# A change to a kernel

A Trainium2 kernel in Tile. Each change is traced through the code before it is run; then its result is given, and at the end why.

## The inputs

From the reference program:

~~~python
D_MODEL = 1024
BATCH = 1
SEQ = 512
DEPTH = 2
CHUNK = 64
Q_BLOCK = 128
A_WIDTH = D_MODEL // 2
CONV_WIDTH = 31
B_WIDTH = D_MODEL // 2
LRU_BLOCKS = 8
LRU_BLOCK_DIM = B_WIDTH // LRU_BLOCKS
LRU_CONV_WIDTH = 4
LRU_C = 8.0
IN_WIDTH = 2 * A_WIDTH + 2 * B_WIDTH
DIFF_HEADS = D_MODEL // 128
DIFF_HEAD_DIM = 64
DIFF_V_DIM = 2 * DIFF_HEAD_DIM
QK_WIDTH = DIFF_HEADS * 2 * DIFF_HEAD_DIM
V_WIDTH = DIFF_HEADS * DIFF_V_DIM
ROPE_THETA = 10000.0
D_FF = ((8 * D_MODEL // 3 + 255) // 256) * 256
LN_EPS = 1e-5
DN_ALPHA = (2 * DEPTH) ** 0.25
DN_BETA = (8 * DEPTH) ** -0.25
N_EVEN = (DEPTH + 1) // 2
N_ODD = DEPTH // 2
NEG_INF = -1e30
HEAD_DIM = 64
H_SB = 4
H_FOX = 4
H_MLA = 4
H_DIL = 4
N_HEADS_OUT = H_SB + H_FOX + H_MLA + H_DIL
D_MIX = N_HEADS_OUT * HEAD_DIM
MLA_Q_LORA = 256
MLA_KV_LORA = 128
MLA_NOPE = 64
MLA_ROPE = 32
MLA_V = HEAD_DIM
DIL_BRANCHES = ((128, 1), (512, 4), (2048, 16))
N_BR = len(DIL_BRANCHES)
N_SB = 3 * H_SB * HEAD_DIM
N_GROUPS = 4
TOP_K = 2
def setup_inputs(seed=0):
    out = dict(first_inputs(seed))
    for name, value in second_inputs(seed + 1).items():
        if name != "x":
            out[name + "_2"] = value
    return out
def setup_inputs(seed=0):
    import zlib
    import numpy as np
    out = dict(_drawn_inputs(seed))
    spreads = {}
    factors = {'even_b_in': 3.58,
     'even_conv_b': 4.077,
     'even_cnorm_g': 5.371,
     'even_cnorm_b': 6.999,
     'even_lru_conv_b': 3.647,
     'even_b_a': 42.303,
     'even_b_x': 33.098,
     'odd_subln_g': 5.683,
     'b_forget_2': 8.0,
     'g_cq_2': 8.0,
     'g_ckv_2': 5.064,
     'g_head_2': 3.994,
     'b_group_2': 23.966,
     'b_expert_2': 8.0}
    for name, (base, spread) in spreads.items():
        noise = np.random.default_rng([zlib.crc32(name.encode()), seed]).standard_normal(out[name].shape)
        drawn = base * np.exp(spread * noise) if base else spread * noise
        out[name] = __import__('jax').numpy.asarray(drawn.astype(out[name].dtype))
    for name, factor in factors.items():
        out[name] = (out[name] * factor).astype(out[name].dtype)
    return out
~~~

## The kernel

This version passes the check below. Parts that the changes do not touch are left out, as marked.

~~~python
import math
from types import SimpleNamespace
from functools import partial
from itertools import cycle
from contextlib import ExitStack, contextmanager, nullcontext
import numpy as np
import concourse.bass as bass
import concourse.tile as tile
from concourse import mybir
from concourse._compat import with_exitstack
F32 = mybir.dt.float32
F32R = mybir.dt.float32r
BF16 = mybir.dt.bfloat16
I32 = mybir.dt.int32
AF = mybir.ActivationFunctionType
ALU = mybir.AluOpType
AX = mybir.AxisListType.X
PSUM = bass.MemoryType.PSUM
DRAM = bass.MemoryType.DRAM
P = 128
T = 512
NT = T // P
D = 1024
KD = D // P
DFF = 2816
ALPHA = math.sqrt(2.0)
LN_EPS = 1e-5
LAMBDA_INIT = 0.8 - 0.6 * math.exp(-0.3)
NEG = -1e30
NE = 16
# ... lines 31 to 36 stand in the diff
DBUF = 24
HELD = 4
PTAPS = 10
L0ORDER = (0, 4, 5, 1, 6, 7, 2, 3)
MIX = dict(mm=2, s=2, t=2, o=2)
DIFF = dict(mm=2, s=2, t=2, o=2)
_COLS = {}
def _cols_layout():
# ... lines 45 to 53 left out
NCOLS = _cols_layout()
_CF = {}
def _consts():
    parts = []
    at = 0
# ... lines 59 to 66 left out
    add("ident", np.eye(P))
# ... lines 68 to 79 left out
    add("iota", np.tile(f[None, :], (P, 1)))
    add("iota_p", p[:, None])
    add("hval", np.tile(np.arange(8)[None, :], (P, 1)))
# ... lines 83 to 86 left out
    c0 = _CF["iota"]
# ... lines 88 to 101 left out
    return np.concatenate(parts, axis=1)
CONSTS = _consts()
class _Net:
    def __init__(self, ctx, tc, a, out):
# ... lines 106 to 116 left out
        self.xs = [self.keep.tile([P, D], F32, name=f"x{i}") for i in range(NT)]
# ... lines 118 to 122 left out
    def load_constants(self):
        nc = self.nc
        self.cols = self.const.tile([P, NCOLS], F32, name="cols")
        nc.scalar.dma_start(self.cols, self.a["cols"])
# ... lines 127 to 130 left out
        nc.vector.tensor_copy(self.identb, self.c("ident"))
        self.ident = self.c("ident")
# ... lines 133 to 150 left out
    def c(self, name):
        o, n = _CF[name]
        return self.cf[:, o:o + n]
# ... lines 154 to 157 left out
    def col(self, name, i=0):
        o = _COLS[name] + i
        return self.cols[:, o:o + 1]
    def uid(self, s):
        self.n += 1
        return f"{s}_{self.n}"
    def banks(self, **bufs):
        free = iter(range(8))
        self.bank = {tag: cycle([next(free) for _ in range(n)]) for tag, n in bufs.items()}
    def ps(self, tag):
        return self.psum.tile([P, T], F32, tag=f"bank{next(self.bank[tag])}", name=self.uid(tag))
    def sm(self, shape, dtype=F32, tag=None, bufs=None):
        tag = tag or "sm" + "x".join(map(str, shape)) + str(dtype)[-4:]
        return self.small.tile(shape, dtype, tag=tag, name=self.uid("sm"), bufs=bufs)
    def split(self, hi, lo, x, eng=None):
        ins = self.nc.scalar.activation(hi, x, AF.Copy)
        self.last_lo = (eng or self.nc.vector).tensor_sub(lo, x, hi)
        return ins
# ... lines 176 to 179 left out
    def ring_tiles(self, pool, raws, parts):
        self.raws = self.raws + [pool.tile([P, 2048], F32, name=self.uid("raw")) for _ in range(raws)]
        self.parts = self.parts + [tuple(pool.tile([P, 2048], F32R, name=self.uid("wpart")) for _ in range(2))
                                   for _ in range(parts)]
        self.at = [0, 0]
    @contextmanager
    def ring_order(self, order, pool=None):
        parts = self.parts
        more = [tuple(pool.tile([P, 2048], F32R, name=self.uid("wmore")) for _ in range(2))] if pool else []
        self.parts, self.at[1] = [(parts + more)[n] for n in order], 0
        yield
        self.parts, self.at[1] = parts, 0
    def after_norm(self, wait=True):
        return self.tc.issue_after(self.ln_end.ins) if wait and self.ln_end else nullcontext()
    def weights(self, ap, kk, meanwhile=None, wait=False, pieces=1):
# ... lines 195 to 198 left out
        pieces = 4 if meanwhile else pieces
        for i in range(pieces):
            cs = slice(i * n // pieces, (i + 1) * n // pieces)
            if meanwhile:
                meanwhile(i)
            self.nc.sync.dma_start(raw[:, cs], ap[:, cs])
            with self.after_norm(wait):
                self.split(hi[:, cs], lo[:, cs], raw[:, cs])
# ... lines 207 to 213 left out
    def stationary(self, w, xT, cols, ps=None, toks=slice(0, T)):
        ps = self.ps("mm") if ps is None else ps
        for k in range(KD):
            self.mm3(ps[:, toks], [t[:, k, cols] for t in w], [t[:, k, toks] for t in xT],
                     k == 0, k == KD - 1)
        return ps
    def stationary_group(self, items, xT, between=(), tags=("mm",) * 4):
        out = [self.ps(t) for _, t in zip(items, tags)]
        for toks in [slice(0, 256), slice(256, T)] if between else [slice(0, T)]:
            for n, (o, (w, cols)) in enumerate(zip(out, items)):
                if between and toks.start == 0 and 1 <= n <= 2:
                    between[n - 1]()
                self.stationary(w, xT, cols, o, toks)
        return out
    def first_group(self, items, xT, rows):
        turn0, turn1, gain = self.late_ln(rows, on_pool=True)
        with self.tc.manual_schedule(engines={self.nc.tensor.engine}):
# ... lines 231 to 233 left out
    def project(self, hT, chunks, kts, scale, tile_major):
        nc = self.nc
        for half in range(2):
# ... lines 237 to 242 left out
            last = half == 1 and tile_major
            order = [(w, i) for i in range(NT) for w in ws] if last else [(w, i) for w in ws for i in range(NT)]
            for (w, k0, kk), i in order:
                if ps[i] is None:
# ... lines 247 to 250 left out
                if k0 + kk == kts:
                    nc.vector.scalar_tensor_tensor(self.xs[i][:, cs], self.xs[i][:, cs], scale, ps[i],
                                                   op0=ALU.mult, op1=ALU.add)
                    if last:
# ... lines 255 to 271 left out
    def ln_rows(self, li, t):
        self.nc.sync.dma_start(t, self.a["rows"][li:li + 1].to_broadcast([P, 2, D]))
        return t[:, 0], t[:, 1]
    def rsqrt(self, v, n):
        self.last_rsqrt = self.nc.gpsimd.tensor_tensor(v, v, self.half[:, :n], op=ALU.pow)
    def ln_scale(self, src, eps):
        nc = self.nc
        st = self.sm([P, 2, 6])
        for h in range(2):
            nc.vector.bn_stats(st[:, h], src[h])
        mv = self.sm([P, 2])
        nc.vector.bn_aggr(mv, st)
# ... lines 284 to 295 left out
    def ln_turned(self, i, li, bufs, bank="s"):
        nc = self.nc
        xT = self.xT
        for h in range(2):
            ps = self.ps(bank)
            for f in range(4):
                nc.tensor.transpose(ps[:, f * P:(f + 1) * P], self.xs[i][:, (4 * h + f) * P:(4 * h + f + 1) * P],
                                    self.ident)
            for f in range(4):
                n, fs = 4 * h + f, slice(f * P, (f + 1) * P)
                g, b = self.col("ln_g", 8 * li + n), self.col("ln_b", 8 * li + n)
# ... lines 307 to 311 left out
            self.last_act = self.split(o[0], o[1], bufs[h].rearrange("p (f t) -> p f t", f=4))
    def finish_ln(self, gen, li, bufs, eps=LN_EPS):
        self.late_li = li
        with self.tc.manual_schedule(engines={self.nc.tensor.engine}):
            for i, *src in gen:
                self.ln_norm(i, eps, *src)
                if 1 <= i < NT - 1:
                    self.ln_turned(i - 1, li, bufs[2 * i - 2:2 * i])
    def route_norm(self, l, li, steps):
        nc = self.nc
        mm = nc.tensor.matmul
        gb = self.ln_rows(li, self.raws[1].rearrange("p (a d) -> p a d", a=2))
        turned, stats = {}, {}
        def turn(i, h):
            ps, buf = self.ps("s"), self.grab()
            for f in range(4):
                fs = slice((4 * h + f) * P, (4 * h + f + 1) * P)
                nc.tensor.transpose(ps[:, f * P:(f + 1) * P], self.xs[i][:, fs], self.ident)
# ... lines 330 to 333 left out
            turned[i, h] = buf
        def logits(i):
            z = self.ps("o")[:, :20]
            for k in range(KD):
                mm(z, lhsT=turned[i, k // 4][:, k % 4 * P:(k % 4 + 1) * P], rhs=self.route_w[:, k, :20],
                   start=k == 0, stop=k == KD - 1)
            self.drop(turned[i, 0], turned[i, 1])
# ... lines 341 to 344 left out
        def norm(i):
# ... lines 346 to 349 left out
            with self.tc.issue_after(self.last_rsqrt.ins):
                nc.gpsimd.tensor_add(x, x, gb[1])
        for i in range(NT):
# ... lines 353 to 356 left out
            if i:
                turn(i - 1, 1)
# ... lines 359 to 362 left out
            turn(i, 0)
# ... lines 364 to 366 left out
        turn(NT - 1, 1)
        logits(NT - 1)
        norm(NT - 1)
    def late_ln(self, buf, bank="s", on_pool=False):
        def turn(i):
# ... lines 372 to 374 left out
        def gain():
            g, b = self.ln_rows(self.late_li, buf)
            eng = self.nc.gpsimd if on_pool else self.nc.vector
            with self.tc.issue_after((self.last_rsqrt if on_pool else self.ln_end).ins):
# ... lines 379 to 381 left out
        return [partial(turn, i) for i in range(2)] + [gain]
    def last_ln(self, gen, g, b, eps):
        nc = self.nc
        def finish(i):
            for cs in [slice(0, D)] if i < 2 else [slice(0, T), slice(T, D)]:
# ... lines 387 to 390 left out
        with self.tc.manual_schedule(engines={nc.tensor.engine, nc.gpsimd.engine, nc.vector.engine}):
# ... lines 392 to 397 left out
    def load_xT(self, g):
        x = self.xs[g]
        self.nc.sync.dma_start(x, self.a["xT"][:, 2 * g * T:(2 * g + 2) * T])
        for h in range(2):
            self.split(self.xT[0][:, 2 * g + h], self.xT[1][:, 2 * g + h], x[:, h * T:(h + 1) * T])
    def load_x(self):
        for i in range(NT):
            self.nc.scalar.dma_start(self.xs[i], self.a["xtok"][:, i * D:(i + 1) * D])
    def ffn(self, l, li):
        nc, tc, a, xT = self.nc, self.tc, self.a, self.xT
        with tc.tile_pool(name=f"ffn{l}", bufs=1) as pool, self.ring_order(((0, 1, 2, 3), (2, 3, 0, 1))[l], pool):
            rows = pool.tile([P, 2, D], F32, name=self.uid("rows"))
            m0 = 0
            for g, n in enumerate(FG):
                hT = [pool.tile([P, n, T], F32R, tag=f"h{i}", name=self.uid("h")) for i in range(2)]
                m = 0
                while m < n:
                    first = g == 0 and m == 0
                    step = 2 if first else 1
                    items = []
                    for j in range(step):
                        w = self.weights(a["gu"][l, m0 + m + j], KD, wait=not first, pieces=1 + first)
                        items += [(w, slice(0, P)), (w, slice(P, 2 * P))]
                    ps = self.first_group(items, xT, rows) if first else self.stationary_group(items, xT)
                    for j in range(step):
                        s = pool.tile([P, T], F32, tag="silu", name=self.uid("silu"), bufs=2)
                        nc.scalar.activation(s, ps[2 * j], AF.Silu)
                        nc.vector.tensor_mul(s, s, ps[2 * j + 1])
                        self.split(hT[0][:, m + j], hT[1][:, m + j], s)
# ... lines 427 to 436 left out
                last = g == len(FG) - 1
                gen = self.project(hT, chunks, n, ALPHA if g == 0 else 1.0, last)
                if last:
                    self.finish_ln(gen, li, [rows[:, n // 2, n % 2 * T:n % 2 * T + T] for n in range(4)])
                else:
                    for _ in gen:
                        pass
                m0 += n
    def conv_lru(self, li):
        nc, tc, a, xT = self.nc, self.tc, self.a, self.xT
        with tc.tile_pool(name="l0", bufs=1) as pool:
# ... lines 448 to 450 left out
            for n, c in enumerate(L0ORDER):
# ... lines 452 to 464 left out
                if c == 7:
                    with tc.manual_schedule(engines={nc.scalar.engine}):
# ... lines 467 to 594 left out
    def diff_attention(self, li):
        nc, tc, a, xT = self.nc, self.tc, self.a, self.xT
        with tc.tile_pool(name="l1", bufs=1) as pool, self.ring_order((2, 3, 0, 1), pool):
# ... lines 598 to 603 left out
            with tc.manual_schedule(engines={nc.tensor.engine}):
# ... lines 605 to 620 left out
                turned = lambda hs: sum((self.diff_turned(heads[h], h, gcol) for h in hs), [])
# ... lines 622 to 624 left out
                last = lambda i: self.out_add(xT, range(4, 8), (14, 15), 0, 1.0, False, [i])
# ... lines 626 to 633 left out
        nc.vector.tensor_reduce(s, pr, axis=AX, op=ALU.add)
# ... lines 635 to 742 left out
        at = []
# ... lines 744 to 748 left out
        for _, _, _, f in sorted(at, key=lambda x: x[:3]):
# ... lines 750 to 761 left out
        for _ in range(4):
# ... lines 763 to 791 left out
    def mixing(self, l, li):
        nc, tc, a, xT = self.nc, self.tc, self.a, self.xT
        small = self.small
        with tc.tile_pool(name=f"mix{l}", bufs=1) as pool, tc.tile_pool(name=f"mixs{l}", bufs=4) as self.small:
# ... lines 796 to 810 left out
            with tc.manual_schedule(engines={tc.nc.tensor.engine}):
# ... lines 812 to 818 left out
                n1 = self.natural(d1)
# ... lines 820 to 851 left out
    def section(self, xT, ids, rope=False, classes=False, first=None):
# ... lines 853 to 888 left out
        for toks in [slice(0, 256), slice(256, T)] if first else [slice(0, T)]:
            for j in range(4):
                if first and toks.start == 0 and 1 <= j <= 2:
                    r.steps.append((0.8, first[j - 1]))
# ... lines 893 to 910 left out
    def exp_rows(self, s, nm, scale, n):
# ... lines 912 to 914 left out
        nc.vector.tensor_reduce(mx, r, axis=AX, op=ALU.max)
# ... lines 916 to 922 left out
    def transposed(self, p, n):
        nc = self.nc
        pt = self.ps("t")
        for c in range(n):
            nc.tensor.transpose(pt[:, c * P:(c + 1) * P], p[:, c * P:(c + 1) * P], self.ident)
        at = self.grab()
# ... lines 929 to 932 left out
        p, at, steps = {}, {}, []
        def s(n):
            p[n] = scores(*units[n])
        def t(n):
            at[n] = self.transposed(*p.pop(n))
# ... lines 938 to 946 left out
    def dilated(self, br, sec):
# ... lines 948 to 958 left out
        def end(h):
# ... lines 960 to 973 left out
        def values(h, at):
# ... lines 975 to 977 left out
            end(h)
# ... lines 979 to 994 left out
        def values2(h, i2, at):
# ... lines 996 to 1002 left out
            if i2:
                end(h)
# ... lines 1005 to 1010 left out
    def natural(self, d):
        nc = self.nc
        buf = self.dram.tile([T, 264], F32, name=self.uid("perm"))
# ... lines 1014 to 1055 left out
    def heads_tile(self, r, out=None):
        r.out = self.outs.pop(0) if out is None else out
        r.o4 = r.out[:, :1024].rearrange("p (i h c) -> p i h c", i=NT, h=4)
    def head_norm(self, o, den, out):
# ... lines 1060 to 1063 left out
        nc.vector.tensor_reduce(ss, sq, axis=AX, op=ALU.add)
        self.drop(buf)
        r = self.sm([P, NT])
        if den is not None:
            nc.vector.reciprocal(r, den)
            for _ in range(2):
# ... lines 1070 to 1072 left out
        if den is not None:
            nc.vector.tensor_mul(ss, ss, r)
        nc.vector.tensor_mul(out, o, ss.unsqueeze(2).to_broadcast([P, NT, 64]))
    def heads_transposed(self, l, g, att, oT):
        nc = self.nc
        def f(kt):
            pt = self.ps("t")
            for i in range(NT):
                c = i * 256 + kt * P
                nc.tensor.transpose(pt[:, i * P:(i + 1) * P], att.out[:, c:c + P], self.ident)
# ... lines 1083 to 1087 left out
    def out_add(self, oT, kts, ids, k0, scale, last, tiles=range(NT)):
        ps = {}
        def f(half, i, n):
# ... lines 1091 to 1095 left out
            if n == len(kts) - 1:
                x = self.xs[i][:, half * T:(half + 1) * T]
                self.nc.vector.scalar_tensor_tensor(x, x, scale, ps[0], op0=ALU.mult, op1=ALU.add)
                if last and i == NT - 1:
# ... lines 1100 to 1139 left out
    def mla_heads(self, l, mla):
# ... lines 1141 to 1143 left out
        def normed(f):
            if f == 0:
                r.cT, r.u = ([self.grab() for _ in range(3)] for _ in range(2))
# ... lines 1147 to 1150 left out
            for i in range(NT):
                nc.tensor.transpose(pt[:, i * P:(i + 1) * P], mla.mt[i][:, f * P:(f + 1) * P], self.ident)
# ... lines 1153 to 1172 left out
        def turned(i):
            for b, dst in zip(qkt[i], (r.qT, r.kT)):
                pt = self.ps("t")
                for h in range(4):
                    nc.tensor.transpose(pt[:96, h * P:(h + 1) * P], b[:, h * 96:(h + 1) * 96], self.ident)
# ... lines 1178 to 1182 left out
        for i in range(NT + 1):
            if i < NT:
                r.steps.append((1.6, partial(project, i)))
            if i:
                r.steps.append((0.9, partial(turned, i - 1)))
        return r
    def rope_rows(self, eng, i, out, x):
        n = x.shape[1]
        cm, sn = (self.c(k)[:, 16 * i:16 * i + 16].unsqueeze(1).to_broadcast([P, n, 16]) for k in ("cosm", "sinm"))
        t = [self.sm([P, n, 16]) for _ in range(4)]
# ... lines 1193 to 1199 left out
    def forget_row(self, l, mla):
        nc = self.nc
        pt = self.ps("t")
        for i in range(NT):
            nc.tensor.transpose(pt[:4, i * P:(i + 1) * P], mla.mt[i][:, 416:420], self.ident)
        bufs = [self.grab() for _ in range(3)]
        y, e, c = (b[:4] for b in bufs)
        nc.vector.tensor_scalar(y, pt[:4], self.cols[:4, _COLS["b_forget"] + l:_COLS["b_forget"] + l + 1], None,
# ... lines 1208 to 1215 left out
        mla.crow = cp = self.pool.tile([96, T], BF16, tag="cp", name=self.uid("cp"))
# ... lines 1217 to 1223 left out
    def softmax_heads(self, sec, q, k, scale, row, end):
# ... lines 1225 to 1228 left out
        def scores(h, i):
# ... lines 1230 to 1232 left out
            if row is not None:
                mm(s[:, :n], lhsT=self.mask("sel")[:96, h * P:(h + 1) * P], rhs=row.crow[:, :n], start=False, stop=False)
            mm(s[:, i * P:n], lhsT=self.identb, rhs=self.mask("m_causal"), start=False, stop=True)
            if (h, i) == (3, NT - 1):
                end()
# ... lines 1238 to 1254 left out
    def stick_breaking(self, sec):
# ... lines 1256 to 1260 left out
        def scores(u):
# ... lines 1262 to 1265 left out
            s = ss[u] = self.ps("st"[u % 2])
# ... lines 1267 to 1305 left out
            if 0 <= u - skew < len(units):
                n = NT - units[u - skew][1]
                r.steps.append((0.21 * n * (n + 1) / 2, partial(sums, u - skew)))
            if 0 <= u - skew - 1 and units[u - skew - 1][1] == 0:
                r.steps.append((0.7, partial(values, units[u - skew - 1][0])))
        return r
    def moe(self, l, li, last):
        nc, tc = self.nc, self.tc
# ... lines 1314 to 1320 stand in the diff
            more = [self.pool.tile([P, D], F32, name=self.uid("raw")) for _ in range(6)]
            self.halves += halves[2:] + more + halves[:2]
            tile_ = lambda shape, dt, name: self.pool.tile(shape, dt, name=self.uid(name))
            self.gT, self.hT = ([tile_([P, k, P], F32R, name) for _ in range(2)] for k, name in ((KD, "gT"), (4, "hT")))
            self.h, self.y = tile_([P, T], F32, "hm"), tile_([P, D], F32, "ym")
            with tc.tile_pool(name=f"route{l}", bufs=1) as rp:
                self.route(rp)
            free = self.xT
            for c in range(2):
                self.parts.append([t[:, 4 * c:4 * c + 4].rearrange("p k n -> p (k n)") for t in free])
            with tc.tile_pool(name=f"last{l}", bufs=1) as rp:
                self.last_rows = rp.tile([P, 2, D], F32, name="rows") if last else None
                self.moe_blocks(li)
        self.raws, self.parts = ring
        with tc.tile_pool(name=f"combine{l}", bufs=1) as pool:
            eps = LN_EPS / ALPHA ** 2
            if last:
                self.last_ln(self.combine(), self.last_rows[:, 0], self.last_rows[:, 1], eps)
            else:
                self.finish_ln(self.combine(), li, [pool.tile([P, T], F32, name=self.uid("turn")) for _ in range(4)], eps)
# ... lines 1341 to 1347 left out
    def moe_fetch(self, q, e=None):
        m, c = self.CHUNKS[q // 2]
        w = self.a[m][self.l, 0:1, c] if e is None else self.a[m][self.l, bass.ds(e, 1), c]
        n = q % 2 * D
        self.nc.sync.dma_start(self.halves[q], w[:, :, n:n + D].rearrange("e p n -> (e p) n"))
    def moe_split(self, q, eng=None):
        n = q % 2 * D
        self.split(*[t[:, n:n + D] for t in self.parts[q // 2]], self.halves[q], eng)
# ... lines 1356 to 1409 stand in the diff
        def replace_first(qs):
            replace(qs, b + 1, *will)
        p1, p3, py = self.ps("mm"), [self.ps("mm"), self.ps("o")], [self.ps("mm") for _ in range(2)]
        h, hT, y, gT = self.h, self.hT, self.y, self.gT
        cs = [slice(0, 256), slice(256, T)]
        pt = self.ps("t")
        def up(p, i, k, cols=slice(0, T)):
            self.mm3(p[:, cols], [t[:, k] for t in gT], [w[:, cols] for w in self.moe_part(i + k // 4, k % 4)],
                     k == 0, k == KD - 1)
        def turn(n):
            for f in (2 * n, 2 * n + 1):
                nc.tensor.transpose(pt[:, f * P:(f + 1) * P], h[:, f * P:(f + 1) * P], self.ident)
        def parts(n):
            self.split(hT[0][:, 2 * n:2 * n + 2], hT[1][:, 2 * n:2 * n + 2],
# ... lines 1424 to 1435 left out
        if last:
# ... lines 1437 to 1446 left out
        if last:
            S = self.moe_part(0, 0)[0].rearrange("p (i t) -> p i t", i=NT)
            for i in range(NT):
                nc.vector.tensor_scalar(S[:, i], self.c("iota"), self.last_tok[:, i:i + 1], None, op0=ALU.is_equal)
            add(0, 1)
        else:
            will = self.moe_turns(b)
            replace_first([0, 1])
        for k in range(KD):
            up(p3[1], 2, k, cs[1])
            if k == 5:
                turn(0)
                parts(0)
        gate(1)
# ... lines 1461 to 1467 stand in the diff
        replace([11])
        for n, ps in enumerate(turned):
            self.split(*[t[:, 4 * n:4 * n + 4] for t in gT], ps)
        down(1, 0)
        if last:
            add(4, 5)
            self.bank["mm"] = cycle((4, 5, 6, 7, 0, 1, 2, 3))
            self.ym = [[self.ps("mm") for _ in range(2)] for _ in range(NT)]
            y = [t.rearrange("p (c k) t -> p c (k t)", c=2) for t in gT]
            for c in range(2):
                down(c, 1)
                self.split(y[0][:, c], y[1][:, c], py[c])
            for c in range(2):
                for i in range(NT):
                    for n in range(2):
                        nc.tensor.matmul(self.ym[i][c], lhsT=S[:, i], rhs=y[n][:, c], start=n == 0, stop=n == 1)
            add(6, 7)
            return
        for c in range(2):
            down(c, 1)
            nc.scalar.activation(y[:, c * T:(c + 1) * T], py[c], AF.Copy)
# ... lines 1489 to 1495 stand in the diff
        t = lambda shape, dt=F32, pool=pool: pool.tile([P] + list(shape), dt, name=self.uid("rt"))
        bc = lambda x, n, shape: x.unsqueeze(n).to_broadcast([P] + list(shape))
        mm = nc.tensor.matmul
        counts = t([9, NE], BF16)
        v.memset(counts, 0.0)
        with self.tc.manual_schedule(engines={nc.sync.engine}):
            for i, qs in enumerate(((), (2, 3), (4, 5), range(6, 12))):
                nc.sync.dma_start(self.xd[i * P:(i + 1) * P, :], self.xs[i])
# ... lines 1504 to 1506 left out
        fw = bc(self.c("firstw"), 1, [20, 4])
        def first_max(x):
            m, q, mark = t([20]), t([20]), t([20, 4])
            v.tensor_reduce(m, x, axis=AX, op=ALU.max)
            v.tensor_tensor(mark, x, bc(m, 2, [20, 4]), op=ALU.is_equal)
            v.tensor_mul(mark, mark, fw)
            v.tensor_reduce(q, mark, axis=AX, op=ALU.max)
            v.tensor_tensor(mark, mark, bc(q, 2, [20, 4]), op=ALU.is_equal)
# ... lines 1515 to 1517 left out
        m1, mark, place = first_max(lg)
        og = place[:, :, 0]
        rest = t([20, 4])
        v.scalar_tensor_tensor(rest, mark, -3e38, lg, op0=ALU.mult, op1=ALU.add)
        v.tensor_mul(A[:, 0], bc(og, 3, [NT, 4, 4]), place[:, :, 1:])
        m2, _, place = first_max(rest)
        v.tensor_mul(A[:, 1], bc(og, 3, [NT, 4, 4]), place[:, :, 1:])
        A = A.rearrange("p c i g e -> p c (i g e)")
        v.tensor_add(counts[:, 4:8].rearrange("p i e -> p (i e)"), A[:, 0], A[:, 1])
        before = self.ps("mm")[:, :80]
# ... lines 1528 to 1530 left out
        before = before.rearrange("p (i e) -> p i e", e=NE)
        ge, ds, d = t([NT, 4]), t([NT, 4]), t([NT])
        v.tensor_sub(ge, lg.rearrange("p (i r) c -> p i r c", i=NT)[:, :, 0], bc(m1[:, :, 0], 2, [NT, 4]))
        v.tensor_sub(ds, m2[:, :, 1:], m1[:, :, 1:])
        v.tensor_mul(ds, ds, og)
        v.tensor_reduce(d, ds, axis=AX, op=ALU.add)
        nc.scalar.activation(ge, ge, AF.Exp)
        last = nc.scalar.activation(d, d, AF.Exp)
        with self.tc.issue_after(last.ins):
            nc.scalar.preload_act_table_set("silu_and_others")
        r0, first = t([NT]), self.y[:, :T].rearrange("p (i s) -> p i s", i=NT)
        with self.tc.manual_schedule(engines={v.engine, nc.tensor.engine}):
            v.tensor_scalar(r0, counts[:, 4:8, 0], -float(T), float(T), op0=ALU.mult, op1=ALU.add)
            v.tensor_add(r0, r0, before[:, :NT, 0])
            v.tensor_tensor(first, bc(self.c("iota"), 1, [NT, P]), bc(r0, 2, [NT, P]), op=ALU.is_equal)
            def tokens(h):
                ps = self.ps("s")
                for f in range(4):
                    fs = slice((4 * h + f) * P, (4 * h + f + 1) * P)
                    for i in range(NT):
                        mm(ps[:, f * P:(f + 1) * P], lhsT=self.xs[i][:, fs], rhs=first[:, i], start=i == 0, stop=i == NT - 1)
                return partial(self.split, *[g[:, 4 * h:4 * h + 4] for g in self.gT], ps.rearrange("p (f t) -> p f t", f=4))
            split = [tokens(0)]
            nb, end, one, st = (t([NE]) for _ in range(4))
            v.memset(one, 1.0)
            cmp = t([NE, 4])
            v.tensor_tensor(cmp, bc(before[:, NT], 2, [NE, 4]), bc(self.c("some"), 1, [NE, 4]), op=ALU.is_ge)
            v.tensor_reduce(nb, cmp, axis=AX, op=ALU.add)
# ... lines 1559 to 1564 stand in the diff
            v.tensor_mul(tmp[0], A4, bc(before[:, :NT], 1, [2, NT, NE]))
            v.tensor_mul(tmp[1].rearrange("p c i e -> p (c i) e"), A4.rearrange("p c i e -> p (c i) e"), bc(st, 1, [8, NE]))
            v.tensor_reduce(rk, tmp[0].rearrange("p c i e -> p (c i) e"), axis=AX, op=ALU.add)
            v.tensor_reduce(bs, tmp[1].rearrange("p c i e -> p (c i) e"), axis=AX, op=ALU.add)
            cmp = t([8, 3])
            v.tensor_tensor(cmp, bc(rk, 2, [8, 3]), bc(self.c("full"), 1, [8, 3]), op=ALU.is_ge)
# ... lines 1571 to 1626 stand in the diff
        buf = self.grab()
        self.route_w = buf[:, :320].rearrange("p (k e) -> p k e", k=KD)
        self.route_sum, b_route = buf[:, 320:360], buf[:, 360:380]
        nc.sync.dma_start(b_route, self.a["b_route"][l:l + 1, :].to_broadcast([P, 20]))
        for n, name in enumerate(("ln_g", "ln_b")):
            o, w = _COLS[name] + 8 * li, self.route_w[:, :, 20 * n:20 * n + 20]
            nc.sync.dma_start(w, self.a["w_route"][l].rearrange("p (k e) -> p k e", k=KD))
            nc.vector.tensor_mul(w, w, self.cols[:, o:o + KD].unsqueeze(2).to_broadcast([P, KD, 20]))
        ps = self.ps("o")[:, :40]
        for k in range(KD):
            nc.tensor.matmul(ps, lhsT=self.negones, rhs=self.route_w[:, k], start=k == 0, stop=k == KD - 1)
        nc.vector.tensor_scalar(self.route_sum[:, :20], ps[:, :20], -1.0, None, op0=ALU.mult)
        nc.vector.tensor_sub(self.route_sum[:, 20:], b_route, ps[:, 20:])
        self.halves = [self.raws[0][:, n * D:(n + 1) * D] for n in range(2)]
# ... lines 1641 to 1677 stand in the diff
    usual = dict(mm=4, s=2, t=1, o=1)
    def part(k, f, banks=usual):
        if True:
            n.banks(**banks)
            f()
            if stop == k:
                [f() for f in n.late_ln(n.ring.tile([P, 2, D], F32, name="rows"))]
    n.late_ln, late = lambda *x, **k: 3 * [lambda *x: setattr(n, 'hold', False)], n.late_ln
    if stop is not None and stop > 100:
        l = 0
        if stop > 101:
# ... lines 1689 to 1693 left out
            n.last_act = n.split(n.parts[0][0][:, :1], n.parts[0][1][:, :1], n.xs[0][:, 1:2])
# ... lines 1695 to 1719 left out
def _layout(i):
# ... lines 1721 to 1724 left out
    o["xtok"] = x.reshape(NT, P, D).transpose(1, 0, 2).reshape(P, NT * D)
# ... lines 1726 to 1743 left out
    for l in range(2):
        both = np.concatenate([i["ffn_w_gate"][l], i["ffn_w_up"][l]], axis=1)
# ... lines 1746 to 1762 left out
    both = np.concatenate([i["w_group_2"], i["w_expert_2"]], axis=2)
    o["w_route"] = np.stack([_b_chunk(w, 0, 8, 0, 20) for w in both])
    o["b_route"] = np.concatenate([i["b_group_2"], i["b_expert_2"]], axis=1)
    o["w_uqkv"] = np.stack([np.concatenate([_b_chunk(w, 0, 2, 0, 384), wk], axis=1)
                            for w, wk in zip(i["w_uq_2"], i["w_ukv_2"])])
    cols = np.zeros((P, NCOLS), np.float32)
    def put(name, v, at=0):
        v = v.reshape(-1, P).T
        cols[:, _COLS[name] + at:_COLS[name] + at + v.shape[1]] = v
# ... lines 1772 to 1785 left out
    for l in range(2):
        cols[:4, _COLS["b_forget"] + l] = i["b_forget_2"][l]
# ... lines 1788 to 1794 left out
    o["cols"] = cols
    o["rows"] = np.stack(rows).reshape(-1, 2, D)
    return {k: np.ascontiguousarray(v, np.float32) for k, v in o.items()}
def kernel(**inputs):
# ... lines 1799 to 1805 left out
    out = nc.dram_tensor("out_0_dram", (T, D), F32, kind="ExternalOutput").ap()
# ... lines 1807 to 1809 left out
    return r.results[0]["out_0_dram"].reshape(1, T, D)
~~~

## The check

Each version is built for the chip and then run in the instruction-level simulator with its race detector on. The run must end, and the outputs must be finite and agree with the reference within bounds. A version can fail by a data race, a semaphore race, a deadlock, NaN or inf, wrong values, a read of memory that it has not written, or a refusal by the build. The simulator fills memory that was never written with NaN and refuses most reads of bytes that still belong to an earlier tile. Tile gives a tile its slot at its first write; tiles of one tag take their slots in the order in which the code first writes them, while other ready work may be reordered; a deadlock over slots is found when the kernel is built.

## Change 1, to the kernel above

~~~diff
--- before.py
+++ after.py
@@ -31,6 +31,7 @@
 DE = 512
 MAXB = NE + 7
 SUREB = 8
+FIRST = MAXB + 1
 FG = (7, 7, 8)
 RAW, PARTS = 2, 3
 NBUF = 15
@@ -1314,7 +1315,7 @@
         self.xd = self.dram.tile([T, D], F32, name=self.uid("xd"))
         self.yd = self.dram.tile([2 * T, D], F32, name=self.uid("yd"))
         with tc.tile_pool(name=f"moe{l}", bufs=1) as self.pool:
-            self.xg = [self.pool.tile([P, D], F32, name=self.uid("xg")) for _ in range(2)]
+            self.xg = self.pool.tile([P, D], F32, name=self.uid("xg"))
             ring = self.raws, self.parts
             self.ring_tiles(self.pool, 1, 1)
             halves = [r[:, n * D:(n + 1) * D] for r in self.raws[1:] for n in range(2)]
@@ -1356,54 +1357,55 @@
     def moe_part(self, i, k):
         return [t[:, k * T:(k + 1) * T] for t in self.parts[i]]
     def on_sync(self, name, b):
-        o = {"expert": 0, "after": MAXB + 1, "fetch": 3 * MAXB + 3}[name] + b
+        o = {"after": 1, "fetch": 3}[name] * (FIRST + 2) + b
         return self.nc.sync.value_load(self.tab[0:1, o:o + 1], min_val=0, max_val=NE - 1)
     def moe_turns(self, b):
-        o = 2 * MAXB + 2 + b
+        o = 2 * (FIRST + 2) + b
         e = mybir.EngineType
         return (self.nc.values_load(self.tab[0:1, o:o + 1], engines=(e.Activation, e.DVE), min_val=0, max_val=1),
                 self.on_sync("fetch", b))
     def moe_gather(self, b):
-        if b < MAXB:
-            self.nc.gpsimd.indirect_dma_start(out=self.xg[b % 2], out_offset=None, in_=self.xd,
-                                              in_offset=bass.IndirectOffsetOnAxis(ap=self.gidx[:, b:b + 1], axis=0))
-    def moe_turned(self, b):
+        self.nc.gpsimd.indirect_dma_start(out=self.xg, out_offset=None, in_=self.xd,
+                                          in_offset=bass.IndirectOffsetOnAxis(ap=self.gidx[:, b:b + 1], axis=0))
+    def moe_turned(self):
         for h in range(2):
             ps = self.ps("s")
             for f in range(4):
                 self.nc.tensor.transpose(ps[:, f * P:(f + 1) * P],
-                                         self.xg[b % 2][:, (4 * h + f) * P:(4 * h + f + 1) * P], self.ident)
+                                         self.xg[:, (4 * h + f) * P:(4 * h + f + 1) * P], self.ident)
             yield ps.rearrange("p (f t) -> p f t", f=4)
     def moe_blocks(self, li):
         nc, tc = self.nc, self.tc
         with tc.manual_schedule():
-            e = self.on_sync("after", 0)
+            e = self.on_sync("after", FIRST)
             for q in range(4):
                 self.moe_fetch(q, e)
-            for b in range(MAXB - 1):
-                if b == 1:
-                    if self.last_rows is not None:
-                        self.ln_rows(li, self.last_rows)
-                    nblk = nc.values_load(self.tab[0:1, 4 * MAXB + 4:], min_val=SUREB, max_val=MAXB)
-                with (tc.If(nblk > b + 1) if b + 1 >= SUREB else nullcontext()):
-                    self.moe_block(b)
-            self.moe_block(None)
+            self.moe_block(0)
+            if self.last_rows is not None:
+                self.ln_rows(li, self.last_rows)
+            nblk = nc.values_load(self.tab[0:1, 4 * (FIRST + 2):], min_val=SUREB, max_val=MAXB)
+            def blocks(n):
+                with tc.If(nblk > MAXB - n):
+                    if n > 1:
+                        blocks(n - 1)
+                    self.moe_block(n)
+            blocks(MAXB - SUREB)
+            for b in range(MAXB - SUREB + 1, MAXB):
+                self.moe_block(b)
     def moe_block(self, b):
         nc, tc = self.nc, self.tc
-        last = b is None
-        if last:
-            e = mybir.EngineType
-            was, fetch_was = nc.values_load(self.last_turn[0:1, :], engines=(e.Activation, e.DVE), min_val=0, max_val=1), None
-        else:
-            self.moe_gather(b + 2)
-            was, fetch_was = self.moe_turns(b - 1) if b else (None, None)
+        first, last = b == 0, b == MAXB - 1
+        was, fetch_was = (None, None) if first else self.moe_turns(b - 1)
+        place = b
+        if first:
+            b = FIRST
         def replace(qs, at=b, turn=was, fetch=fetch_was):
-            with (tc.If(turn > 0) if at != 0 else tc.issue_after(self.routed.ins)):
+            with (tc.If(turn > 0) if turn is not None else tc.issue_after(self.routed.ins)):
                 for q in qs:
-                    if at != 0 or q > 5:
+                    if turn is not None or q > 5:
                         self.moe_split(q)
             if not last:
-                with (tc.If(fetch > 0) if at else nullcontext()):
+                with (tc.If(fetch > 0) if fetch is not None else nullcontext()):
                     e = self.on_sync("after", at)
                     for q in qs:
                         self.moe_fetch(q, e)
@@ -1461,7 +1463,9 @@
         replace([10, 9])
         if last:
             add(2, 3)
-        turned = [] if last else list(self.moe_turned(b + 1))
+        turned = [] if last else list(self.moe_turned())
+        if b + 2 < MAXB or first:
+            self.moe_gather(b if first else b + 2)
         down(0, 0)
         turn(1)
         parts(1)
@@ -1489,7 +1493,7 @@
             if c == 0:
                 replace_first([2, 3])
         nc.gpsimd.indirect_dma_start(out=self.yd, in_=y, in_offset=None, bounds_check=2 * T - 1, oob_is_err=False,
-                                     out_offset=bass.IndirectOffsetOnAxis(ap=self.sidx[:, b:b + 1], axis=0))
+                                     out_offset=bass.IndirectOffsetOnAxis(ap=self.sidx[:, place:place + 1], axis=0))
     def route(self, pool):
         nc = self.nc
         v = nc.vector
@@ -1559,6 +1563,10 @@
             v.tensor_scalar(nb[:, 0:1], nb[:, 0:1], 1.0, None, op0=ALU.max)
             v.tensor_tensor_scan(end, one, nb, 0.0, op0=ALU.mult, op1=ALU.add)
             v.tensor_sub(st, end, nb)
+            shift, cols = t([1]), t([MAXB + 2])
+            v.tensor_scalar(shift, end[:, NE - 1:], -1.0, float(MAXB), op0=ALU.mult, op1=ALU.add)
+            v.tensor_copy(cols, self.c("iota")[:, :MAXB + 2])
+            v.tensor_scalar(cols[:, MAXB:], self.c("iota")[:, 1:3], shift, None, op0=ALU.add)
             A4 = A.rearrange("p c (i e) -> p c i e", i=NT)
             tmp = [self.h[:, 128 * n:128 * n + 128].rearrange("p (c i e) -> p c i e", c=2, i=NT) for n in range(2)]
             rk, bs, hi = t([8]), t([8]), t([8])
@@ -1571,56 +1579,53 @@
             v.tensor_reduce(hi, cmp, axis=AX, op=ALU.add)
             v.tensor_add(bs, bs, hi)
             v.scalar_tensor_tensor(rk, hi, -128.0, rk, op0=ALU.mult, op1=ALU.add)
-            BV, L = t([8, 3, MAXB], BF16), t([8, P], BF16)
+            v.tensor_scalar(cmp[:, :, 0], bs, 0.5, shift, op0=ALU.is_ge, op1=ALU.mult)
+            v.tensor_add(bs, bs, cmp[:, :, 0])
+            nc_ = MAXB + 2
+            BV, L = t([8, 3, nc_], BF16), t([8, P], BF16)
             B = BV[:, :, 2]
-            v.tensor_tensor(B, bc(bs, 2, [8, MAXB]), bc(self.c("iota")[:, :MAXB], 1, [8, MAXB]), op=ALU.is_equal)
+            v.tensor_tensor(B, bc(bs, 2, [8, nc_]), bc(cols, 1, [8, nc_]), op=ALU.is_equal)
             v.tensor_scalar(BV[:, :, 0], B, self.c("iota_p"), None, op0=ALU.mult)
-            v.tensor_mul(BV[:, :, 1], B, bc(self.c("hval"), 2, [8, MAXB]))
+            v.tensor_mul(BV[:, :, 1], B, bc(self.c("hval"), 2, [8, nc_]))
             for h in range(2):
                 c = slice(4 * h, 4 * h + 4)
                 v.tensor_tensor(L[:, c], bc(self.c("iota"), 1, [4, P]), bc(rk[:, c], 2, [4, P]), op=ALU.is_equal)
             pi = self.ps("mm")
-            n = 3 * MAXB
+            n = 3 * nc_
             for ci in range(8):
                 mm(pi[:, :n], lhsT=L[:, ci], rhs=BV[:, ci].rearrange("p a b -> p (a b)"), start=ci == 0, stop=ci == 7)
             split.append(tokens(1))
-            self.route_table(t, bc, nb, end, one, st, split[0])
+            self.route_table(t, bc, nb, end, one, st, shift, split[0])
             gs, s, gates = t([NT]), t([NT]), self.gates
             v.tensor_reduce(gs, ge, axis=AX, op=ALU.add)
             v.tensor_scalar(s, d, 1.0, None, op0=ALU.add)
             v.scalar_tensor_tensor(s, s, ALPHA, gs, op0=ALU.mult, op1=ALU.mult)
             v.reciprocal(gates[:, 0], s)
             v.tensor_mul(gates[:, 1], gates[:, 0], d)
-            sv, ch, pc = t([MAXB]), t([MAXB]), t([3, MAXB])
+            sv, ch, pc = t([nc_]), t([nc_]), t([3, nc_])
             v.tensor_copy(pc, pi[:, :n].rearrange("p (a b) -> p a b", a=3))
             v.scalar_tensor_tensor(sv, pc[:, 1], 128.0, pc[:, 0], op0=ALU.mult, op1=ALU.add)
             v.tensor_scalar(ch, sv, 511.5, -512.0, op0=ALU.is_ge, op1=ALU.mult)
-            self.gidx, self.sidx = t([MAXB], I32, self.pool), t([MAXB], I32, self.pool)
+            self.gidx, self.sidx = t([nc_], I32, self.pool), t([nc_], I32, self.pool)
             v.tensor_add(self.gidx, sv, ch)
             v.tensor_scalar(ch, pc[:, 2], -4096.0, 4096.0, op0=ALU.mult, op1=ALU.add)
             v.tensor_add(sv, sv, ch)
-            self.moe_gather(1)
+            self.moe_gather(MAXB)
             v.tensor_copy(self.sidx, sv)
             split[1]()
             self.routed = self.last_lo
             for q in range(2, 6):
                 self.moe_split(q, nc.gpsimd)
-            blocks = end[:, NE - 1:]
-            self.last_tok, at = t([NT], F32, self.pool), t([1], I32, self.pool)
-            v.tensor_scalar(ch, self.c("iota")[:, :MAXB], 1.0, blocks, op0=ALU.add, op1=ALU.is_equal)
-            v.tensor_mul(ch, ch, sv)
-            sl, tok = t([1]), t([1])
-            v.tensor_reduce(sl, ch, axis=AX, op=ALU.add)
-            v.tensor_copy(at, sl)
-            v.tensor_scalar(tok, sl, 511.5, -512.0, op0=ALU.is_ge, op1=ALU.mult)
-            v.scalar_tensor_tensor(tok, sl, 0.5, tok, op0=ALU.add, op1=ALU.add)
+            self.last_tok, at, tok = t([NT], F32, self.pool), sv[:, MAXB - 1:MAXB], t([1])
+            v.tensor_scalar(tok, at, 511.5, -512.0, op0=ALU.is_ge, op1=ALU.mult)
+            v.scalar_tensor_tensor(tok, at, 0.5, tok, op0=ALU.add, op1=ALU.add)
             v.tensor_scalar(self.last_tok, self.c("some"), -1.0, tok, op0=ALU.mult, op1=ALU.add)
-            v.tensor_scalar(bs, bs, 1.0, blocks, op0=ALU.add, op1=ALU.is_equal)
+            v.tensor_scalar(bs, bs, MAXB - 1.0, None, op0=ALU.is_equal)
             v.tensor_mul(bs, bs, gates[:, :2].rearrange("p c i -> p (c i)"))
             v.tensor_add(gates[:, 2], bs[:, :NT], bs[:, NT:])
         nc.gpsimd.memset(self.y, 0.0)
         nc.gpsimd.indirect_dma_start(out=self.yd, in_=self.y, in_offset=None, bounds_check=2 * T - 1, oob_is_err=False,
-                                     out_offset=bass.IndirectOffsetOnAxis(ap=at, axis=0))
+                                     out_offset=bass.IndirectOffsetOnAxis(ap=self.sidx[:, MAXB - 1:MAXB], axis=0))
     def moe_first(self, l, li):
         nc = self.nc
         self.l = l
@@ -1641,37 +1646,35 @@
         for q in range(2):
             self.moe_fetch(q)
             self.moe_split(q)
-    def route_table(self, t, bc, nb, end, one, st, meanwhile):
+    def route_table(self, t, bc, nb, end, one, st, shift, meanwhile):
         v = self.nc.vector
         nz, cz = t([NE]), t([NE])
         v.tensor_scalar(nz, nb, 0.5, None, op0=ALU.is_ge)
         v.tensor_tensor_scan(cz, one, nz, 0.0, op0=ALU.mult, op1=ALU.add)
-        n1 = MAXB + 1
-        cmp, eb, self.tab = self.y[:, T:T + n1 * NE].rearrange("p (a b) -> p a b", b=NE), t([4, n1]), t([4 * n1 + 1], I32, self.pool)
-        row = bc(self.c("iota")[:, :n1], 2, [n1, NE])
-        started = t([n1])
-        v.tensor_tensor(cmp, bc(end, 1, [n1, NE]), row, op=ALU.is_le)
+        n = FIRST + 2
+        cmp, eb, self.tab = self.y[:, T:T + n * NE].rearrange("p (a b) -> p a b", b=NE), t([4, n]), t([4 * n + 1], I32, self.pool)
+        block, started = t([n]), t([n])
+        v.tensor_scalar(block[:, :FIRST], self.c("iota")[:, :FIRST], shift, 0.0, op0=ALU.subtract, op1=ALU.max)
+        v.tensor_copy(block[:, FIRST:], self.c("iota")[:, :2])
+        row = bc(block, 2, [n, NE])
+        v.tensor_tensor(cmp, bc(end, 1, [n, NE]), row, op=ALU.is_le)
         v.tensor_reduce(eb[:, 0], cmp, axis=AX, op=ALU.add)
-        v.tensor_tensor(cmp, bc(st, 1, [n1, NE]), row, op=ALU.is_le)
-        v.tensor_mul(cmp, cmp, bc(nz, 1, [n1, NE]))
+        v.tensor_tensor(cmp, bc(st, 1, [n, NE]), row, op=ALU.is_le)
+        v.tensor_mul(cmp, cmp, bc(nz, 1, [n, NE]))
         v.tensor_reduce(started, cmp, axis=AX, op=ALU.add)
         meanwhile()
-        v.tensor_tensor(cmp, bc(cz, 1, [n1, NE]), bc(started, 2, [n1, NE]), op=ALU.is_le)
+        v.tensor_tensor(cmp, bc(cz, 1, [n, NE]), bc(started, 2, [n, NE]), op=ALU.is_le)
         v.tensor_reduce(eb[:, 1], cmp, axis=AX, op=ALU.add)
-        v.tensor_tensor(eb[:, 2, :MAXB], eb[:, 0, 1:], eb[:, 0, :MAXB], op=ALU.not_equal)
-        v.tensor_scalar(cmp[:, :MAXB, 0], self.c("iota")[:, 1:n1], end[:, NE - 1:], None, op0=ALU.is_lt)
-        v.tensor_mul(eb[:, 2, :MAXB], eb[:, 2, :MAXB], cmp[:, :MAXB, 0])
-        v.scalar_tensor_tensor(eb[:, 3, :MAXB], eb[:, 1, 1:], NE - 0.5, eb[:, 2, :MAXB], op0=ALU.is_lt, op1=ALU.mult)
+        m = n - 1
+        v.tensor_tensor(eb[:, 2, :m], eb[:, 0, 1:], eb[:, 0, :m], op=ALU.not_equal)
+        v.tensor_scalar(cmp[:, :m, 0], block[:, 1:], end[:, NE - 1:], None, op0=ALU.is_lt)
+        v.tensor_mul(eb[:, 2, :m], eb[:, 2, :m], cmp[:, :m, 0])
+        v.scalar_tensor_tensor(eb[:, 3, :m], eb[:, 1, 1:], NE - 0.5, eb[:, 2, :m], op0=ALU.is_lt, op1=ALU.mult)
         v.tensor_scalar(eb[:, :2], eb[:, :2], NE - 1.0, None, op0=ALU.min)
-        v.tensor_copy(self.tab[:, :2 * n1], eb[:, :2].rearrange("p a b -> p (a b)"))
+        v.tensor_copy(self.tab[:, :2 * n], eb[:, :2].rearrange("p a b -> p (a b)"))
         for r in (2, 3):
-            v.tensor_copy(self.tab[:, r * n1:(r + 1) * n1 - 1], eb[:, r, :MAXB])
-        v.tensor_copy(self.tab[:, 4 * n1:], end[:, NE - 1:])
-        v.tensor_scalar(started[:, :MAXB], self.c("iota")[:, :MAXB], 2.0, end[:, NE - 1:], op0=ALU.add, op1=ALU.is_equal)
-        v.tensor_mul(started[:, :MAXB], started[:, :MAXB], eb[:, 2, :MAXB])
-        v.tensor_reduce(nz[:, :1], started[:, :MAXB], axis=AX, op=ALU.add)
-        self.last_turn = t([1], I32, self.pool)
-        v.tensor_copy(self.last_turn, nz[:, :1])
+            v.tensor_copy(self.tab[:, r * n:r * n + m], eb[:, r, :m])
+        v.tensor_copy(self.tab[:, 4 * n:], end[:, NE - 1:])
 @with_exitstack
 def tile_net(ctx: ExitStack, tc: tile.TileContext, a: dict, out: bass.AP, stop=None):
     n = _Net(ctx, tc, a, out)
~~~

### Trace

1. Hunks in order.
 - `FIRST = MAXB + 1`: MAXB = 16+7 = 23, so FIRST = 24.
 - `self.xg` shrinks from two [P, D] tiles to one.
 - `on_sync`, `moe_turns`: row stride of `self.tab` becomes FIRST+2 = 26; the "expert" name goes.
 - `moe_gather`, `moe_turned`: single buffer, no bounds test.
 - `moe_blocks`: block 0, then nested `tc.If`, then unconditional blocks.
 - `moe_block`: first/last by index, `place`, `b = FIRST` for the first; the `replace` tests use `turn`/`fetch`.
 - The gather moves behind `moe_turned`; the scatter uses `place`.
 - `route`: new `shift`, `cols`; `bs` shifted; index width 25; last-block columns read directly.
 - `route_table`: new `block` row, width 26; `last_turn` removed.

2. Which blocks run? `blocks(15)` opens `tc.If(nblk > 8)`, recurses to n=1 with `nblk > 22`, and each level emits `moe_block(n)` after the inner one. Execution order is thus 1, 2, ..., 15, then `range(16, 23)` always. nblk=8: 0 and 16..22, eight blocks. nblk=9: 15 joins, nine. nblk=23: all 23. Total blocks lie in 8..23: 1024 assignments over 128 give at least 8, and sum of ceilings over 16 experts is at most (1024+16·127)/128, floored to 23. With expert 0 empty but forced to 1, fifteen others give at most 22, again 23. The count matches.

3. Does the placement agree? `shift` = 23 − nblk. `cmp[:, :, 0]` = (bs ≥ 0.5)·shift, so block 0 stays at 0 and block j goes to j+shift; the last goes to 22. `cols[:, :23]` = 0..22, and `cols[:, MAXB:]` is written over with iota 1,2 plus shift, hence columns 23 and 24 hold blocks 1 and 2. The first copy covers all 25 columns, so nothing is unwritten. At nblk=8, columns 23, 24 equal positions 16, 17, the first two that run afterwards. Duplicate matches across columns are harmless because each column is summed on its own.

4. Operands of these instructions: `shift` is [P,1] fp32, used as a scalar pointer beside an immediate, with SBUF fp32 inputs all starting at partition 0. `block` is max(iota − shift, 0) on 24 entries, then 0,1. `B` is [8,25] from `bs` and `cols`; bf16 holds 0..127 and 0..7 exactly. `pi[:, :75]` fits one 512-column bank; the eight matmuls keep start on the first and stop on the last. `pc` is [3,25] and matches n=75.

5. Table entries: `tab` has 4·26+1 = 105 words. Rows 0 and 1 are copied whole (0..51); rows 2 and 3 write 52..76 and 78..102; 104 gets nblk. Words 77 and 103 remain unwritten. Are they read? The largest `moe_turns` argument is 24, giving 76 and 102. `on_sync("after", 25)` reads 26+25 = 51, in row 1. nblk is read from `4 * (FIRST + 2)` = 104. None reads 77 or 103. `eb[:, 2:4]` is read only over m=25 columns, as written.

6. Meaning of entries: index 24 is block 0 and 25 is block 1, so the first block's turn/fetch compare blocks 0 and 1. The next block, position 1+shift, calls `moe_turns(shift)`: `block[shift]` = 0 and `block[shift+1]` = 1, the same comparison. That keeps weight state consistent over skipped blocks. Middle, b=18 at shift 15: `moe_turns(17)` compares blocks 2 and 3. Index 23 compares nonsense (block nblk against 0), but no call passes 23. `min` with 15 bounds the expert loads within max_val; turn and fetch are 0 or 1.

7. `replace` in the first block: `turn` is None, so the `issue_after(self.routed.ins)` arm and `q > 5` test hold as at=0 did before. `fetch is not None` gives a null context. `replace_first` passes at=25 with `will`, so the If arm is taken. In block 22, `last` suppresses the fetch; `was` = `moe_turns(21)` compares the last two blocks, replacing `last_turn`. In block 21, fetch at entry 21 needs another nonempty expert not yet started: with all nonempty experts counted, eb row 1 reaches 16, failing `< 15.5`; fetch is 0.

8. Does one `xg` lose data? Route gathers column 23 (block 1). First block: `list(self.moe_turned())` emits eight transposes of block 1, then `moe_gather(24)` brings block 2. Block at b turns b+1, then gathers b+2. At b=20 it gathers 22; at 21 it turns 22 and gathers none; 22 turns none. At nblk=8, block 16 turns column 24 (= position 17) and gathers 18. The generator is exhausted before the gather is traced, so program order is read then write. It is a write-after-read on one tile, which Tile tracks from its access history and guards with a semaphore.

9. Could that wait close a cycle? GpSimd now holds gather b+2 until the PE transposes end, then scatters y. The transposes await the previous gather, already earlier on that queue, and PSUM "s" banks freed by the split into gT. Neither awaits this block's scatter. PSUM use per block is unchanged: four "mm", one "o", two "s", one "t".

10. Scatter: the first uses `sidx[:, 0:1]`, block 0; others use b. Unfilled rows have 4096 added, past `bounds_check=2 * T - 1`. The zero scatter now uses `sidx[:, 22:23]`, the last block's slots, and `at = sv[:, 22:23]` gives the value that the masked sum formerly selected. `sv` is not altered after `v.tensor_copy(self.sidx, sv)`. `bs == 22` selects the last block's gates. Block 22 returns before its scatter.

11. Scratch and space: `cmp` in `route_table` takes y[512 : 512+26·16 = 928], inside 1024, disjoint from `first` in y[:, :512]; memset of y is a later tracked write. Persistent space falls by 4096 B for xg; the new small tiles add a few hundred bytes per partition.

12. Nested Ifs: the passing code already nests `replace` Ifs in block Ifs; here the depth reaches about sixteen. Tile states an If is a discrete scheduling unit and generates the semaphores; no depth limit is stated. nblk is loaded before the nest on every engine, after block 0, as earlier. Lines 1424 to 1446 are left out, so whether one tests `b` is not visible.

13. Weighing: no printed line shows a wrong index or unwritten read. The riskiest new access is `moe_gather` overwriting the single `xg`; `turned = [] if last else list(self.moe_turned())` in front of it makes the reads precede it, with Tile ordering the pair. The remaining risk is deep If nesting in the builder. The forecast is a pass.

Verdict before the run: it passes the check (chance of passing: 80 in 100).

### Result

The version passed the check.

## Why change 1 passed

A near version produced NaN or inf:

~~~text
NonfiniteError: yd_1145_11451 has 12288 nan elements, 9.375%
~~~

From that version to this one:

~~~diff
--- before.py
+++ after.py
@@ -1397,4 +1397,5 @@
         first, last = b == 0, b == MAXB - 1
         was, fetch_was = (None, None) if first else self.moe_turns(b - 1)
+        place = b
         if first:
             b = FIRST
@@ -1493,5 +1494,5 @@
                 replace_first([2, 3])
         nc.gpsimd.indirect_dma_start(out=self.yd, in_=y, in_offset=None, bounds_check=2 * T - 1, oob_is_err=False,
-                                     out_offset=bass.IndirectOffsetOnAxis(ap=self.sidx[:, b:b + 1], axis=0))
+                                     out_offset=bass.IndirectOffsetOnAxis(ap=self.sidx[:, place:place + 1], axis=0))
     def route(self, pool):
         nc = self.nc
~~~

The change takes the first block out of the ordinary numbering: `b = FIRST` makes b 24, so its table and gather lookups use the extra columns. Its scatter must still use column 0. `cols[:, MAXB:]` fills columns 23 and 24 with blocks 1 and 2 a second time, so `self.sidx[:, 24:25]` lists block 2's slots. `place = b`, taken before the renumbering, keeps column 0 for the scatter.

The near version lacked that line and scattered with `self.sidx[:, b:b + 1]`. Column 24 exists, so the index raised no error. Block 0's results went to block 2's rows, which block 2's own scatter also addresses, and no scatter addressed block 0's rows. The simulator fills unwritten memory with NaN. 12288 elements at 9.375% mean a read of 131072, which is 128 rows of 1024 columns with 12 rows bad. The message names `yd` but not the reader, whose lines are left out.

The rule comes from the code: every row of `yd` that is read needs a scatter to address it, a block's own or, for the last block's rows, the zero scatter. On a chip the unwritten rows would hold whatever lay in DRAM (not run).

The trace in hindsight. Step 10 decided it: "The first uses `sidx[:, 0:1]`, block 0; others use b" is exactly what the near version lacked. Steps 3 and 8 supply the meaning of columns 23 and 24. Step 13 named `xg` as the riskiest access; its order holds, but the near failure lay in the scatter index.

Step 9 is false for the last block. "PSUM use per block is unchanged: four "mm", one "o", two "s"" fits only the others: block 22 draws eight more "mm" tiles for `self.ym`, twelve in all, and no "s" tile, because `turned` is empty. The change leaves that as it was.

The pass settles, for the build and for the path that the simulator ran, step 12's doubt about nesting about sixteen deep. Step 12's remark on whether unseen lines test `b` rested on left-out code.

To carry over. When a loop index is renumbered so that one trip can use spare table columns, check every later use of that index separately. A scatter through a duplicated column stays in bounds yet leaves the original rows unwritten.
